# A change to a kernel

A Trainium2 kernel in Tile. Each change is traced through the code before it is run; then its result is given, and at the end why.

## The inputs

From the reference program:

~~~python
D_MODEL = 1024
BATCH = 1
SEQ = 1024
DEPTH = 1
DEC_BATCH = 8
DEC_SEQ = 8
PAST_LEN = 8192
PAGE_SIZE = 128
SSD_EXPAND = 2
SSD_WIDTH = SSD_EXPAND * D_MODEL
SSD_HEAD_DIM = 64
SSD_HEADS = SSD_WIDTH // SSD_HEAD_DIM
SSD_GROUPS = 8
SSD_HEADS_PER_GROUP = SSD_HEADS // SSD_GROUPS
SSD_STATE = 128
SSD_CONV = 4
SSD_CHUNK = 128
SSD_CONV_DIM = SSD_WIDTH + 2 * SSD_GROUPS * SSD_STATE
S5_WIDTH = D_MODEL
S5_GROUP_SIZE = 16
S5_GROUPS = S5_WIDTH // S5_GROUP_SIZE
S5_STATE = 64
DT_MIN = 0.001
DT_MAX = 0.1
NORM_EPS = 1e-6
PROJ_SIZES = (SSD_WIDTH, SSD_CONV_DIM, SSD_HEADS, S5_WIDTH, S5_WIDTH, D_MODEL, D_MODEL)
PROJ_DIM = sum(PROJ_SIZES)
kernel_name = 'hybrid_ssd_s5_gated_decode_step'
_first_inputs = setup_inputs
_narrow_inputs = setup_inputs
~~~

The reference program's inputs, by name, type and shape:

~~~text
x_prompt: float32 [1, 1024, 1024]
x_sample: float32 [8, 8, 1024]
state_conv: float32 [1, 8, 3, 4096]
state_ssm: float32 [1, 8, 32, 64, 128]
state_s5_re: float32 [1, 8, 64, 64]
state_s5_im: float32 [1, 8, 64, 64]
norm_w: float32 [1, 1024]
w_in: float32 [1, 1024, 10272]
conv_w: float32 [1, 4, 4096]
conv_b: float32 [1, 4096]
dt_bias: float32 [1, 32]
A_log: float32 [1, 32]
D_ssd: float32 [1, 32]
ssd_norm_w: float32 [1, 2048]
w_down_ssd: float32 [1, 2048, 1024]
lam_re: float32 [1, 64, 64]
lam_im: float32 [1, 64, 64]
log_dt: float32 [1, 64]
B_re: float32 [1, 64, 64, 16]
B_im: float32 [1, 64, 64, 16]
C_re: float32 [1, 64, 16, 64]
C_im: float32 [1, 64, 16, 64]
D_s5: float32 [1, 1024]
w_glu: float32 [1, 1024, 1024]
b_glu: float32 [1, 1024]
w_down_s5: float32 [1, 1024, 1024]
w_out: float32 [1, 1024, 1024]
final_norm_w: float32 [1024]
~~~

## The kernel

This version passes the check below. Parts that the changes do not touch are left out, as marked.

~~~python
import math
from contextlib import ExitStack
import numpy as np
import concourse.bacc as bacc
import concourse.bass as bass
import concourse.tile as tile
from concourse import mybir
from concourse.bass_utils import run_bass_kernel_spmd
F32 = mybir.dt.float32
F32R = mybir.dt.float32r
I32 = mybir.dt.int32
AF = mybir.ActivationFunctionType
ALU = mybir.AluOpType
MUL, ADD, SUB, MAX, MIN = ALU.mult, ALU.add, ALU.subtract, ALU.max, ALU.min
P = 128
TOK = 1088
BLOCKS = ((0, 512), (512, 288), (800, 288))
HALF, QTR = 544, 272
RAW = 4
RATE_S5, RATE_SSD = 1.45, 1.5
WARM = 8
EPS = 1e-6
NOSYNC = mybir.DependencyInfo(mybir.DependencyClass.NoSync, mybir.DependencyReason.DATA)
NEG = -1e30
W_GLU, W_DS5, W_DSSD, W_OUT = 80, 88, 96, 112
C_ID, C_TRI, C_NEG, C_STRI, C_SNEG, C_SBLK, C_SB8, C_EYE, C_ONE, C_R4 = 0, 128, 256, 384, 448, 512, 576, 584, 600, 728
NCONST = 732
K_NW, K_CW, K_CB, K_SNW, K_BG, K_DS, K_D5, K_DTB, K_AL, K_FW = 0, 8, 136, 168, 184, 192, 208, 216, 248, 280
NPACK = 288
class Ordered:
    def __init__(self, tc, engine):
        self.tc, self.engine, self.last = tc, engine, None
    def __getattr__(self, name):
        f = getattr(self.engine, name)
        def call(*args, **kw):
            ins = f(*args, **kw).ins
            if self.last is not None:
                self.tc.add_manual_dep(ins, self.last.name, NOSYNC, reason="order")
            self.last = ins
        return call
class Kernel:
    def __init__(self, ctx, tc, a):
        self.ctx, self.tc, self.a, self.nc = ctx, tc, a, tc.nc
        self.n = 0
        self.pe = Ordered(tc, tc.nc.tensor)
        self.sync0 = Ordered(tc, tc.nc.sync)
        self.side = []
        self.credit = 0.0
    def pool(self, name, side=None, **kw):
        p = self.tc.tile_pool(name=name, bufs=1, side=side, reuse_waits="tile", **kw)
        return p
    def name(self, s):
        self.n += 1
        return f"{s}_{self.n}"
    def t(self, pool, shape, tag, bufs=1, dt=F32):
        return pool.tile(shape, dt, tag=tag, bufs=bufs, name=self.name(tag))
    def mm(self, *args, **kw):
        self.pe.matmul(*args, **kw)
    def tr(self, *args):
        self.pe.transpose(*args)
    def psum(self, tag):
        bufs = {"d": 3, "t": 2, "y": 2, "s": 1}[tag]
        return self.pp.tile([P, 512], F32, tag=tag, bufs=bufs, name=self.name("ps" + tag))
    def rsqrt_steps(self, pool, v, shape, tag, V):
        y = self.t(pool, shape, tag + "y")
        w = self.t(pool, shape, tag + "w")
        V.tensor_scalar(y.bitcast(I32), v.bitcast(I32), 1, None, op0=ALU.logical_shift_right)
        yield y
# ... lines 69 to 72 left out
        for _ in range(3):
# ... lines 74 to 78 left out
            yield y
    def rsqrt(self, pool, v, shape, tag, V=None):
        for y in self.rsqrt_steps(pool, v, shape, tag, V or self.nc.vector):
            pass
        return y
    def weights(self, idx, sync=None, S=None, V=None, width=P):
        nc = self.nc
        raw = self.t(self.wp, [P, 8, width], "raw", 2)
        hi = self.t(self.wp, [P, 8, width], "whi", 2, F32R)
        lo = self.t(self.wp, [P, 8, width], "wlo", 2, F32R)
        (sync or nc.sync).dma_start(raw, self.a["wt"][idx] if idx is not None else self.a["wdt"])
        if S is None:
            self.split((hi, lo, raw), nc.scalar, nc.vector)
        return hi, lo, raw
    @staticmethod
    def split(w, S, V):
        hi, lo, raw = w
        S.copy(hi, raw)
        V.tensor_tensor(lo, raw, hi.bitcast(F32), op=SUB)
    def dense(self, idx, xh, xl, evac, width=P, blocks=BLOCKS, w=None):
        wh, wl, _ = w or self.weights(idx, width=width)
        n = 8
        for bi, (b0, nb) in enumerate(blocks):
            ps = self.psum("d")
            for k in range(n):
                for j, (l, m) in enumerate(((wh, xh), (wl, xh), (wh, xl))):
                    self.mm(ps[:width, :nb], l[:, k % 8], m[k][:, b0:b0 + nb],
                            start=k == 0 and j == 0, stop=k == n - 1 and j == 2)
            evac(bi, b0, nb, ps[:width, :nb])
            yield
    def drive(self, main, rate=0.0):
        for _ in main:
            self.credit += rate
            while self.credit >= 1:
                self.credit -= 1
                self.stage()
    def stage(self):
        while self.side:
            try:
                next(self.side[0])
                return True
            except StopIteration:
                self.side.pop(0)
        return False
    def flush(self):
        while self.stage():
            pass
        self.credit = 0.0
    def cmul(self, E, tmp, shape, ore, oim, ar, ai, br, bi, tag="cm"):
        for o, x, y, op in ((ore, br, bi, SUB), (oim, bi, br, ADD)):
            t1 = self.t(tmp, shape, tag + "1")
            t2 = self.t(tmp, shape, tag + "2")
            E.tensor_tensor(t1, ar, x, op=MUL)
            E.tensor_tensor(t2, ai, y, op=MUL)
            E.tensor_tensor(o, t1, t2, op=op)
    def setup(self):
        nc, ctx = self.nc, self.ctx
        self.cp = ctx.enter_context(self.pool("const", side="left"))
        self.wp = ctx.enter_context(self.pool("weights", side="left"))
        self.sg = ctx.enter_context(self.pool("stage", side="left"))
        self.pp = ctx.enter_context(self.pool("psum", space=bass.MemoryType.PSUM))
        self.dp = ctx.enter_context(self.tc.tile_pool(name="dram", bufs=1, space=bass.MemoryType.DRAM))
        self.cn = self.t(self.cp, [P, NCONST], "cn")
        self.pk = self.t(self.cp, [P, NPACK], "pk")
        cn = self.cn
        self.ident = cn[:, C_ID:C_ID + P]
        self.tri = cn[:, C_TRI:C_TRI + P]
        self.neg = cn[:, C_NEG:C_NEG + P]
        self.ones = cn[:, C_ONE:C_ONE + P]
        self.d = {}
        for nm, sh in (("cs", [32, TOK]), ("yz", [16, P, TOK]), ("ssq", [8, TOK]), ("rs", [8, TOK]),
                       ("sz5", [8, P, TOK]), ("ta", [8, P, TOK]), ("tb", [8, P, TOK]), ("mb", [8, P, TOK])):
            self.d[nm] = [self.dp.tile(sh[1:], F32, tag=f"{nm}{i}", name=f"d_{nm}{i}") for i in range(sh[0])] \
                if len(sh) == 3 else self.dp.tile(sh, F32, tag=nm, name=f"d_{nm}")
    def zt(self):
        return self.t(self.sg, [P, 512], "zt", 3)
    def norm_in(self, tiles, dst):
        nc, a, pk = self.nc, self.a, self.pk
        V, S, G = Ordered(self.tc, nc.vector), Ordered(self.tc, nc.scalar), Ordered(self.tc, nc.gpsimd)
        sync = self.sync0
        self.hh = [self.t(self.hp, [P, TOK], f"hh{k}", dt=F32R) for k in range(8)]
        self.hl = [self.t(self.hp, [P, TOK], f"hl{k}", dt=F32R) for k in range(8)]
        ws, bank, raw = {}, {}, {}
        W = HALF // 4
        nw = lambda k: pk[:, K_NW + k:K_NW + k + 1]
        sl = lambda h: slice(HALF * h, HALF * h + HALF)
        part = lambda h, b: slice(HALF * h + QTR * b, HALF * h + QTR * b + QTR)
        def weight(j, cuts=(0, 8)):
            ws[j] = [self.t(self.wp, [P, 8, P], tag, 2, dt) for tag, dt in (("whi", F32R), ("wlo", F32R), ("raw", F32))]
            for k in zip(cuts, cuts[1:]):
                sync.dma_start(ws[j][2][:, slice(*k)], a["wt"][tiles[j]][:, slice(*k)])
                yield
        def weight_split(j, k0, k1):
            wh, wl, wr = (x[:, k0:k1] for x in ws[j])
            S.copy(wh, wr)
            V.tensor_tensor(wl, wr, wh.bitcast(F32), op=SUB)
        def product(j, h, k):
            wh, wl, _ = ws[j]
            for b in range(2):
                if k == 0:
                    bank[j, h, b] = self.psum("tdyddtyd"[4 * h + 2 * (j % 2) + b])
                for i, (l, m) in enumerate(((wh, self.hh), (wl, self.hh), (wh, self.hl))):
                    self.mm(bank[j, h, b][:, :QTR], l[:, k], m[k][:, part(h, b)], start=k + i == 0, stop=k == 7 and i == 2)
        def pair(j, h, lag):
            for k in range(8 + lag):
                if k < 8:
                    product(j, h, k)
                if k >= lag:
                    product(j + 1, h, k - lag)
                for jj, kk in ((j, k), (j + 1, k - lag)):
                    if kk == 7:
                        for b in range(2):
                            ps = bank[jj, h, b][:, :QTR]
                            if jj < RAW:
                                raw[jj, h, b] = self.t(p0, [P, QTR], "z", 12)
                                S.copy(raw[jj, h, b], ps)
                            else:
                                self.silu_evac(dst[jj], HALF * h + QTR * b, ps)
                yield
        def some(g, n):
            for _ in range(n):
                next(g, None)
        with ExitStack() as st:
            p0 = st.enter_context(self.pool("p0", side="left"))
            wu = self.t(p0, [P, P], "wu")
            G.memset(wu, 0.0)
            on = self.t(p0, [P, 32], "on")
            G.memset(on, 1.0)
            acc = [self.psum("s"), None]
            for _ in range(WARM):
                self.mm(acc[0][:, :P], wu, wu, start=True, stop=True)
            xr, sq, half = {}, {}, {}
            rsb = self.t(p0, [P, TOK], "rsb")
            def load(h, k):
                xr[h, k] = self.t(p0, [P, HALF], "x", 16)
                sync.dma_start(xr[h, k], a["xt"][:, k, sl(h)])
            def split_hi(k, h):
                S.activation(self.hh[k][:, sl(h)], xr[h, k], AF.Copy, scale=nw(k))
            def split_lo(k, h):
                V.scalar_tensor_tensor(self.hl[k][:, sl(h)], xr[h, k], nw(k), self.hh[k][:, sl(h)].bitcast(F32), op0=MUL, op1=SUB)
            def square(k, h, E):
                t = sq[h, k] = self.t(p0, [P, HALF], "sq", 6)
                if E is S:
                    S.activation(t, xr[h, k], AF.Square)
                else:
                    E.tensor_tensor(t, xr[h, k], xr[h, k], op=MUL)
            def add(k, h):
                if k == 0 and h:
                    acc[h] = self.psum("s")
                for j in range(4):
                    self.mm(acc[h][32 * j:32 * j + 32, :W], on, sq[h, k][:, W * j:W * j + W], start=k == 0, stop=k == 7)
            def norms(h):
                v = self.t(p0, [P, W], "v", 2)
                V.tensor_scalar(v, acc[h][:, :W], 1.0 / 1024, EPS, op0=MUL, op1=ADD)
                rs = self.rsqrt(p0, v, [P, W], "r", V)
                half[h] = self.t(p0, [P, 4, W], "ex", 2)
                V.tensor_tensor(half[h], rs.unsqueeze(1).to_broadcast([P, 4, W]),
                                self.cn[:, C_R4:C_R4 + 4].unsqueeze(2).to_broadcast([P, 4, W]), op=MUL)
            def spread(h, b):
                ps = self.psum("s")
                self.mm(ps[:, :QTR], self.ones, half[h][:, 2 * b:2 * b + 2].rearrange("p j w -> p (j w)"), start=True, stop=True)
                S.copy(rsb[:, part(h, b)], ps[:, :QTR])
            def gates(h, js):
                for j in js:
                    for b in range(2):
                        z, th = raw[j, h, b], self.t(p0, [P, QTR], "th", 2)
                        G.tensor_tensor(z, z, rsb[:, part(h, b)], op=MUL)
                        S.activation(th, z, AF.Tanh, scale=0.5)
                        V.scalar_tensor_tensor(z, th, 1.0, z, op0=ADD, op1=MUL)
                        sync.dma_start(dst[j][:, part(h, b)], z)
            def finish(h):
                def scale(k):
                    (G if k % 2 else V).tensor_tensor(xr[h, k], xr[h, k], rsb[:, sl(h)], op=MUL)
                scale(0)
                scale(1)
                for k in range(8):
                    if k < 6:
                        scale(k + 2)
                    split_hi(k, h)
                    split_lo(k, h)
                    yield
            w0 = weight(0, (0, 2, 8))
            sync.dma_start(pk[:, :8], a["pk"][:, :8])
            next(w0)
            load(0, 0)
            next(w0)
            load(0, 1)
            some(weight(1), 1)
            for k in range(2, 8):
                load(0, k)
            sync.dma_start(self.cn, a["cn"])
            sync.dma_start(pk[:, 8:], a["pk"][:, 8:])
            for k in range(8):
                load(1, k)
            weight_split(0, 0, 2)
            split_hi(0, 0)
            split_lo(0, 0)
            weight_split(0, 2, 8)
            split_hi(1, 0)
            split_lo(1, 0)
            weight_split(1, 0, 8)
            for k in range(2, 8):
                split_hi(k, 0)
                split_lo(k, 0)
            for k in range(8):
                square(k, 0, S if k in (3, 5, 7) else G)
            for k in range(8):
                split_hi(k, 1)
                split_lo(k, 1)
            for k in range(6):
                square(k, 1, G)
            A = pair(0, 0, 2)
            some(A, 4)
            for k in range(8):
                some(A, 1)
                if k > 1:
                    add(k - 2, 0)
            some(A, 9)
            add(6, 0)
            add(7, 0)
            norms(0)
            some(weight(2), 1)
            some(weight(3), 1)
            A = pair(0, 1, 2)
            for k in range(10):
                some(A, 1)
                if k in (4, 5):
                    spread(0, k - 4)
                if k >= 6:
                    add(2 * k - 12, 1)
                    add(2 * k - 11, 1)
                if k == 6:
                    square(6, 1, S)
                    square(7, 1, S)
            some(A, 9)
            norms(1)
            weight_split(2, 0, 8)
            A = pair(2, 0, 4)
            gates(0, (0, 1))
            some(A, 1)
            weight_split(3, 0, 8)
            for k in range(1, 12):
                some(A, 1)
                if k in (5, 6):
                    spread(1, k - 5)
            some(A, 9)
            gates(1, (0, 1))
            gates(0, (2, 3))
            fA = finish(0)
            A = pair(2, 1, 4)
            for k in range(12):
                some(A, 1)
                some(fA, 1)
            some(A, 9)
            some(weight(4), 1)
            some(weight(5), 1)
            weight_split(4, 0, 8)
            gates(1, (2, 3))
            weight_split(5, 0, 8)
            for _ in finish(1):
                pass
        yield
        for h in range(2):
            yield from pair(4, h, 4)
    def decays(self, p):
        nc, pk, cn = self.nc, self.pk, self.cn
        V, S = nc.vector, nc.scalar
        cp = self.cp
        W = 288
        keep = lambda nm, w=W: self.t(cp, [P, w], nm)
        self.dt, self.ncs, self.dec = keep("dt"), keep("ncs"), keep("dec")
        self.etot, self.etots = keep("etot", 256), keep("etots", 256)
        if True:
            dts = self.t(p, [32, 1115], "xc", 8)
            b1, b2 = (self.t(p, [P, TOK], "ysb", 2) for _ in range(2))
            yield from self.dense(None, self.hh, self.hl,
                                  lambda bi, b0, nb, ps: S.copy(dts[:, b0:b0 + nb], ps), width=32)
            yield
            ps = self.psum("t")
            for c in range(9):
                n = P if c < 8 else 64
                self.tr(ps[:n, c * 32:(c + 1) * 32], dts[:, c * P:c * P + n], self.ident[:32, :32])
            dt = self.dt
# ... lines 362 to 364 left out
            s2, q, da = (b2[:, W * j:W * j + W] for j in range(3))
            nc.gpsimd.memset(v[64:, 256:], 0.0)
            V.tensor_tensor(v3(v)[:, :8], v3(ps[:, :W])[:, :8], bc(K_DTB)[:, :8], op=ADD)
            V.tensor_tensor(v[:64, 256:], ps[:64, 256:W], pk[:64, K_DTB:K_DTB + 32], op=ADD)
# ... lines 369 to 419 left out
    def conv_tile(self, p, idx, mt, out):
        nc = self.nc
        V, S, G = nc.vector, nc.scalar, nc.gpsimd
# ... lines 423 to 426 left out
        def evac(bi, b0, nb, ps):
            if bi < 2:
                S.copy(xp[:, 3 + b0:3 + b0 + nb], ps)
            else:
# ... lines 431 to 436 left out
                W = 1112
# ... lines 438 to 441 left out
                V.scalar_tensor_tensor(xc[:, :W], xp[:, :W], 1.0, xc[:, :W], op0=ADD, op1=MUL)
                out.append(xc)
        yield from self.dense(idx, self.hh, self.hl, evac)
    def gate_tile(self, p, idx, out):
        nc = self.nc
        sz = self.t(p, [P, TOK], "sz", 3)
        out.append(sz)
        def evac(bi, b0, nb, ps):
            th = self.zt()
            nc.scalar.activation(th[:, :nb], ps, AF.Tanh, scale=0.5)
            nc.vector.scalar_tensor_tensor(sz[:, b0:b0 + nb], th[:, :nb], 1.0, ps, op0=ADD, op1=MUL)
        yield from self.dense(idx, self.hh, self.hl, evac)
    def silu_evac(self, dst, b0, ps, sync=None):
        nc, nb = self.nc, ps.shape[1]
        th = self.zt()
        nc.scalar.activation(th[:, :nb], ps, AF.Tanh, scale=0.5)
        nc.vector.scalar_tensor_tensor(th[:, :nb], th[:, :nb], 1.0, ps, op0=ADD, op1=MUL)
        (sync or nc.sync).dma_start(dst[:, b0:b0 + nb], th[:, :nb])
    def silu_out(self, idx, dst):
        yield from self.dense(idx, self.hh, self.hl, lambda bi, b0, nb, ps: self.silu_evac(dst, b0, ps))
    def tanh_out(self, idx, dst):
        nc = self.nc
        def evac(bi, b0, nb, ps):
            th = self.zt()
            nc.scalar.activation(th[:, :nb], ps, AF.Tanh, scale=0.5)
            nc.sync.dma_start(dst[:, b0:b0 + nb], th[:, :nb])
        yield from self.dense(idx, self.hh, self.hl, evac)
    def ssd(self, p, g, xcs, szs):
        nc, a = self.nc, self.a
        V, S, G = nc.vector, nc.scalar, nc.gpsimd
# ... lines 472 to 478 left out
        def prepare(c):
            smp = c == 8
            L = 64 if smp else P
# ... lines 482 to 485 left out
            if smp:
                xs = []
                for src in (x0, x1, Bc, Cc):
                    d = self.t(p, [P, 64], "xsm", 4)
                    G.tensor_copy(d.rearrange("p (b t) -> p b t", t=8),
                                  src[:, 1027:].rearrange("p (b t) -> p b t", t=11)[:, :, :8])
                    xs.append(d)
            else:
                xs = [s[:, cl] for s in (x0, x1, Bc, Cc)]
            pt = self.psum("t")
# ... lines 496 to 498 left out
            m = self.t(p, [P, 4, L], "msk", 2)
            ng = self.cn[:64, C_SNEG:C_SNEG + 64] if smp else self.neg
            V.tensor_tensor(m[:L], ea[:L], ng.unsqueeze(1).to_broadcast([L, 4, L]), op=ADD)
            for h in range(4):
# ... lines 503 to 519 left out
        def outputs(c):
            L, hc, cl, xs, ea, m, bt, xdt, xd, bx = chunk[c]
            smp = c == 8
            if not smp:
# ... lines 524 to 526 left out
                if c == 0:
                    V.tensor_copy(new, sp[:, :256])
                else:
                    V.tensor_tensor(h4(new), h4(state[0]), self.etot[:, hc:hc + 4].unsqueeze(2).to_broadcast([P, 4, 64]), op=MUL)
                    V.tensor_tensor(new, new, sp[:, :256], op=ADD)
# ... lines 532 to 553 left out
        def round_(r):
            L, hc, cl, xs, ea, m, bt, xdt, xd, bx = chunk[8]
            for tag, b in (("s", 4 * r), ("t", 4 * r + 2)):
                sp = self.psum(tag)
                for j in range(2):
                    self.mm(sp[:, 256 * j:256 * j + 256], bx[:, b + j], xd[:64], start=True, stop=True)
                sv = s0[:, b:b + 2].rearrange("p b q -> p (b q)")
                V.tensor_tensor(sv, sv, sp, op=ADD)
        prepare(0)
        yield
        for c in range(9):
            if c < 8:
                prepare(c + 1)
                yield
            outputs(c)
            yield
        for q in range(2):
            V.scalar_tensor_tensor(ys[q], ys[q], 0.5, szs[q], op0=MUL, op1=MUL)
            nc.sync.dma_start(self.d["yz"][2 * g + q], ys[q])
            S.activation(szs[q], ys[q], AF.Square)
        for r in range(2):
            round_(r)
            yield
        nc.sync.dma_start(a["ssm_s"][g], s0)
        ps = self.psum("s")
        for j in range(4):
            for q in range(2):
                self.mm(ps[32 * j:32 * j + 32, :272], self.ones[:, :32], szs[q][:, 272 * j:272 * j + 272], start=q == 0, stop=q == 1)
        r = self.zt()[:, :272]
        S.copy(r, ps[:, :272])
        for j in range(4):
            nc.sync.dma_start(self.d["ssq"][g:g + 1, 272 * j:272 * j + 272], r[32 * j:32 * j + 1])
        yield
    def s5_params(self, p, px):
        nc, a = self.nc, self.a
        V, S, G = nc.vector, nc.scalar, nc.gpsimd
        prm = self.t(p, [P, 3, 32], "prm")
        self.sync0.dma_start(prm, a["s5p"])
        bp = self.t(px, [P, 2, 32, 16], "bp")
        self.sync0.dma_start(bp, a["s5b"])
        self.cp5 = self.t(p, [P, 2, 32, 16], "cp5")
        self.sync0.dma_start(self.cp5, a["s5c"])
        self.st0 = self.t(p, [P, 2, 32, 8], "st0")
        self.sync0.dma_start(self.st0, a["s5s"])
        tm = lambda nm, w=64: self.t(px, [P, w], nm)
        def exp(x, w, nm, want_m1):
            n, e, q = tm(nm + "n", w), tm(nm + "e", w), tm(nm + "q", w)
            V.tensor_scalar(x, x, -87.0, 88.0, op0=MAX, op1=MIN)
            big = 12582912.0 + 127.0
            V.tensor_scalar(n, x, 1.4426950408889634, big, op0=MUL, op1=ADD)
            V.tensor_scalar(e.bitcast(I32), n.bitcast(I32), 23, None, op0=ALU.logical_shift_left)
            V.tensor_scalar(n, n, big, None, op0=SUB)
            V.scalar_tensor_tensor(x, n, -0.693359375, x, op0=MUL, op1=ADD)
            V.scalar_tensor_tensor(x, n, 2.12194440e-4, x, op0=MUL, op1=ADD)
            V.tensor_scalar(q, x, 1.0 / 40320, None, op0=MUL)
            for c in (5040, 720, 120, 24, 6, 2):
                V.scalar_tensor_tensor(q, q, 1.0 / c, x, op0=ADD, op1=MUL)
            V.scalar_tensor_tensor(q, q, 1.0, x, op0=ADD, op1=MUL)
            V.tensor_tensor(q, q, e, op=MUL)
            m1 = None
            if want_m1:
                m1 = tm(nm + "m", w)
# ... lines 616 to 635 left out
        def reduce(x):
            n = tm("rn", 32)
            V.tensor_scalar(n, x, 1.0 / two_pi, 12582912.0, op0=MUL, op1=ADD)
            V.tensor_scalar(n, n, 12582912.0, None, op0=SUB)
            for c in (c1, c2, c3):
                V.scalar_tensor_tensor(x, n, -c, x, op0=MUL, op1=ADD)
# ... lines 642 to 646 left out
        V.tensor_scalar(h, ang, 0.5, None, op0=MUL)
        V.tensor_tensor(h2, h, h, op=MUL)
# ... lines 649 to 651 left out
        V.scalar_tensor_tensor(sn, sn, 1.0, h, op0=ADD, op1=MUL)
# ... lines 653 to 657 left out
        V.scalar_tensor_tensor(sin, cs, 1.0, sn, op0=ADD, op1=MUL)
        V.tensor_scalar(sin, sin, 2.0, None, op0=MUL)
        V.scalar_tensor_tensor(cm1, sn, -2.0, sn, op0=MUL, op1=MUL)
        V.tensor_scalar(cos, cm1, 1.0, None, op0=ADD)
        yield
        a_re, a_im = tm("a_re"), tm("a_im")
        V.tensor_tensor(a_re, mag, cos, op=MUL)
        V.tensor_tensor(a_im, mag, sin, op=MUL)
# ... lines 666 to 669 left out
        V.tensor_tensor(den, lr, lr, op=MUL)
        V.tensor_tensor(t2, li, li, op=MUL)
        V.tensor_tensor(den, den, t2, op=ADD)
# ... lines 673 to 677 left out
        cf = tm("cf")
        self.cmul(V, px, [P, 32], cf[:, :32], cf[:, 32:], m_re, a_im[:, :32], il[:, :32], il[:, 32:])
        b3 = lambda x, n=16: x.unsqueeze(2).to_broadcast([P, 32, n])
        yield
        self.bb = self.t(p, [P, 2, 32, 16], "bb")
        self.cmul(V, px, [P, 32, 16], self.bb[:, 0], self.bb[:, 1], b3(cf[:, :32]), b3(cf[:, 32:]), bp[:, 0], bp[:, 1])
        yield
        ap = self.ap = self.t(p, [P, 2, 32, 9], "ap")
# ... lines 686 to 690 left out
        for lo, n in ((1, 1), (2, 2), (4, 3)):
            self.cmul(V, px, [P, 32, n], ap[:, 0, :, lo + 1:lo + 1 + n], ap[:, 1, :, lo + 1:lo + 1 + n],
                      ap[:, 0, :, 1:1 + n], ap[:, 1, :, 1:1 + n], b3(ap[:, 0, :, lo], n), b3(ap[:, 1, :, lo], n))
        yield
# ... lines 695 to 704 left out
        for n in (1, 2, 4, 8):
            self.cmul(V, px, [P, 32, n], e1[:, 0, :, n:2 * n], e1[:, 1, :, n:2 * n], e1[:, 0, :, :n], e1[:, 1, :, :n],
                      b3(e1[:, 0, :, n - 1], n), b3(e1[:, 1, :, n - 1], n))
        yield
# ... lines 709 to 711 left out
        for lo, hi, n, o in ((1, 1, 1, 2), (1, 2, 1, 3), (2, 2, 1, 4), (1, 4, 3, 5)):
            self.cmul(V, px, [P, 32, n], e16[:, 0, :, o:o + n], e16[:, 1, :, o:o + n], e16[:, 0, :, lo:lo + n], e16[:, 1, :, lo:lo + n],
                      b3(e16[:, 0, :, hi], n), b3(e16[:, 1, :, hi], n))
        self.fin = self.t(p, [P, 2, 32, 9], "fin")
    def u_tile(self, p, i):
        nc = self.nc
        S = nc.scalar
        ub = self.t(p, [P, 8, 136], "ub", 1)
        def evac(bi, b0, nb, ps):
            npr = min(nb, 1024 - b0)
            S.copy(ub[:, :, 8 + b0 // 8:8 + (b0 + npr) // 8], ps[:, :npr].rearrange("p (c j) -> p j c", j=8))
            if npr < nb:
                S.copy(ub[:, :, 0:8], ps[:, npr:].rearrange("p (c j) -> p j c", j=8))
                nc.sync.dma_start(self.ud[i].rearrange("(j k) g c -> (k g) j c", j=8), ub)
        yield from self.dense(48 + i, self.hh, self.hl, evac)
    def s5(self, p):
        nc, a = self.nc, self.a
        V, S, G = nc.vector, nc.scalar, nc.gpsimd
        B = [dict() for _ in range(9)]
        def kernels(i):
# ... lines 732 to 734 left out
            gd = self.dp.tile([P, 240], F32, tag=f"gd{i}", name=f"d_gd{i}")
# ... lines 736 to 738 left out
            CA = self.t(p, [P, 2, 4, 9, 16], "CA", 2)
# ... lines 740 to 776 left out
        def inputs(i):
            b = B[i]
            ps4 = slice(4 * i, 4 * i + 4)
            U = b["U"] = self.t(p, [P, 8, 136], "U")
# ... lines 781 to 840 left out
        def run(g, n):
            for _ in range(n):
                next(g)
                yield
        ker = [kernels(i) for i in range(8)]
        next(ker[0])
        yield
        yield from run(ker[0], 1)
        for i in range(8):
            inp = inputs(i)
            next(inp)
            if i < 7:
                next(ker[i + 1])
            for _ in ker[i]:
                pass
# ... lines 856 to 865 left out
    def gelu_tile(self, p, i):
        nc = self.nc
        V, S = nc.vector, nc.scalar
        yl = self.t(p, [P, 8, 136], "yl", 2)
        nc.sync.dma_start(yl, self.yd[i].rearrange("(i k) g c -> (k g) i c", i=8))
        yg = self.t(p, [P, TOK], "yg", 1)
        S.activation(yg[:, :1024].rearrange("p (c j) -> p j c", j=8), yl[:, :, 8:], AF.Gelu_apprx_tanh)
        S.activation(yg[:, 1024:].rearrange("p (c j) -> p j c", j=8), yl[:, :, :8], AF.Gelu_apprx_tanh)
        S.copy(self.yh[i], yg)
        V.tensor_tensor(self.yl[i], yg, self.yh[i].bitcast(F32), op=SUB)
    def glu(self, p, gh, gl):
        nc, pk = self.nc, self.pk
        V, S, G = nc.vector, nc.scalar, nc.gpsimd
        bh = self.t(p, [P, 8], "bh")
        V.tensor_scalar(bh, pk[:, K_BG:K_BG + 8], 0.5, None, op0=MUL)
        for m in range(8):
            sz = self.t(p, [P, TOK], "sz", 2)
            nc.sync.dma_start(sz, self.d["sz5"][m])
            y = self.t(p, [P, TOK], "y", 1)
            G.tensor_tensor(y, self.yh[m].bitcast(F32), self.yl[m].bitcast(F32), op=ADD)
            G.tensor_tensor(sz, sz, y, op=MUL)
            def evac(bi, b0, nb, ps):
                sl = slice(b0, b0 + nb)
                t = self.zt()[:, :nb]
                S.activation(t, ps, AF.Tanh, scale=0.5, bias=bh[:, m:m + 1])
                V.scalar_tensor_tensor(t, t, 1.0, sz[:, sl], op0=ADD, op1=MUL)
                S.activation(gh[m][:, sl], t, AF.Copy, scale=0.25)
                V.scalar_tensor_tensor(gl[m][:, sl], t, 0.25, gh[m][:, sl].bitcast(F32), op0=MUL, op1=SUB)
            yield from self.dense(W_GLU + m, self.yh, self.yl, evac)
    def down_s5(self, gh, gl):
        nc = self.nc
        for m in range(8):
            def evac(bi, b0, nb, ps):
                sl = slice(b0, b0 + nb)
                tb = self.zt()[:, :nb]
                nc.sync.dma_start(tb, self.d["tb"][m][:, sl])
                nc.vector.scalar_tensor_tensor(tb, tb, 1.0, ps, op0=ADD, op1=MUL)
                nc.sync.dma_start(self.d["mb"][m][:, sl], tb)
            yield from self.dense(W_DS5 + m, gh, gl, evac)
    def group_norms(self, p):
        nc = self.nc
        V = nc.vector
        v = self.t(p, [P, 68], "gv")
        flat = lambda d: d.rearrange("g t -> (g t)").rearrange("(p c) -> p c", c=68)
        nc.sync.dma_start(v, flat(self.d["ssq"]))
        V.tensor_scalar(v, v, 1.0 / 256, EPS, op0=MUL, op1=ADD)
        r = self.rsqrt(p, v, [P, 68], "gn")
        nc.sync.dma_start(flat(self.d["rs"]), r)
    def yn_block(self, p, t0, hs, ls):
        nc = self.nc
        V, S = nc.vector, nc.scalar
        for k in range(16):
            if k % 2 == 0:
                rb = self.t(p, [P, HALF], "rb", 2)
                nc.sync.dma_start(rb, self.d["rs"][k // 2:k // 2 + 1, t0:t0 + HALF].partition_broadcast(P).rearrange("p o t -> p (o t)"))
            yz = self.t(p, [P, HALF], "yz", 3)
            nc.sync.dma_start(yz, self.d["yz"][k][:, t0:t0 + HALF])
            V.scalar_tensor_tensor(yz, yz, self.pk[:, K_SNW + k:K_SNW + k + 1], rb, op0=MUL, op1=MUL)
            h, l = self.t(p, [P, HALF], "ynh", 16, F32R), self.t(p, [P, HALF], "ynl", 16, F32R)
            S.copy(h, yz)
            V.tensor_tensor(l, yz, h.bitcast(F32), op=SUB)
            hs.append(h)
            ls.append(l)
            yield
    def down_ssd(self, p, t0, yn, mh, ml):
        nc = self.nc
        V, S = nc.vector, nc.scalar
        for m in range(8):
            ta, mb = self.t(p, [P, HALF], "ta", 2), self.t(p, [P, HALF], "mb", 2)
            nc.sync.dma_start(ta, self.d["ta"][m][:, t0:t0 + HALF])
            nc.sync.dma_start(mb, self.d["mb"][m][:, t0:t0 + HALF])
            ps = [self.psum("d") for _ in range(2)]
            for half in range(2):
                wh, wl, _ = self.weights(W_DSSD + 2 * m + half)
                for q in range(2):
                    qs = slice(QTR * q, QTR * q + QTR)
                    for k in range(8):
                        yh, yl = (c[8 * half + k][:, qs] for c in yn)
                        for j, (l, r) in enumerate(((wh, yh), (wl, yh), (wh, yl))):
                            self.mm(ps[q][:, :QTR], l[:, k], r, start=half + k + j == 0, stop=half == 1 and k == 7 and j == 2)
                    if half == 1:
                        V.scalar_tensor_tensor(ta[:, qs], ta[:, qs], 1.0, ps[q][:, :QTR], op0=ADD, op1=MUL)
                        V.tensor_tensor(ta[:, qs], ta[:, qs], mb[:, qs], op=ADD)
                        S.activation(mh[m][:, qs], ta[:, qs], AF.Copy, scale=0.5)
                        V.scalar_tensor_tensor(ml[m][:, qs], ta[:, qs], 0.5, mh[m][:, qs].bitcast(F32), op0=MUL, op1=SUB)
                    yield
    def out_proj(self, p, t0, mh, ml, last):
        nc, a = self.nc, self.a
        V, S, G = nc.vector, nc.scalar, nc.gpsimd
        xo = [self.t(p, [P, 8, QTR], "xo", 2) for _ in range(2)]
        for q in range(2):
            nc.sync.dma_start(xo[q], a["xt"][:, :, t0 + QTR * q:t0 + QTR * q + QTR])
        acc = [None, None]
        W = QTR // 4
        todo = []
        def add(q, m, sq):
            if m == 0:
                acc[q] = self.psum("y")
            for j in range(4):
                self.mm(acc[q][32 * j:32 * j + 32, :W], self.ones[:, :32], sq[:, W * j:W * j + W], start=m == 0, stop=m == 7)
        def finish(q):
            v = self.t(p, [P, W], "fv", 2)
            V.tensor_scalar(v, acc[q][:, :W], 1.0 / 1024, EPS, op0=MUL, op1=ADD)
            rs = self.rsqrt(p, v, [P, W], "fr")
            ex = self.t(p, [P, 4, W], "fx")
            V.tensor_tensor(ex, rs.unsqueeze(1).to_broadcast([P, 4, W]),
                            self.cn[:, C_R4:C_R4 + 4].unsqueeze(2).to_broadcast([P, 4, W]), op=MUL)
            yield
            rp = self.psum("t")
            self.mm(rp[:, :QTR], self.ones, ex.rearrange("p j w -> p (j w)"), start=True, stop=True)
            rc = self.zt()
            S.copy(rc[:, :QTR], rp[:, :QTR])
            for i in (5, 0, 1, 2, 6, 3, 4, 7):
                fw, o = self.pk[:, K_FW + i:K_FW + i + 1], xo[q][:, i]
                if i < 5:
                    V.scalar_tensor_tensor(o, o, fw, rp[:, :QTR], op0=MUL, op1=MUL)
                else:
                    G.tensor_scalar(o, o, fw, 1.0, op0=MUL, op1=MUL)
                    G.tensor_tensor(o, o, rc[:, :QTR], op=MUL)
                nc.sync.dma_start(a["y"][:, i, t0 + QTR * q:t0 + QTR * q + QTR], o)
        ws = {}
        order = [(m, q) for m in range(8) for q in range(2)]
        if last:
            order[12:] = [(6, 0), (7, 0), (6, 1), (7, 1)]
        for m, q in order:
            if m not in ws:
                ws[m] = self.weights(W_OUT + m)
            def evac(_, b0, nb, ps):
                o = xo[q][:, m]
                V.tensor_tensor(o, o, ps, op=ADD)
                sq = self.zt()
                S.activation(sq[:, :nb], o, AF.Square)
                if todo:
                    add(*todo.pop())
                todo.append((q, m, sq))
            yield from self.dense(None, mh, ml, evac, blocks=((QTR * q, QTR),), w=ws[m])
            if last and (m, q) == (6, 1):
                first = finish(0)
                next(first)
        if last:
            for _ in first:
                pass
        def end():
            add(*todo.pop())
            for q in (1,) if last else (0, 1):
                f = finish(q)
                next(f)
                yield
                for _ in f:
                    pass
        self.ending = end()
    def build(self):
        nc, a = self.nc, self.a
        self.setup()
        right, left = ExitStack(), ExitStack()
        self.hp = right.enter_context(self.pool("hT", side="right"))
        self.ud = [self.dp.tile([P, 8, 136], F32, tag=f"ud{i}", name=f"d_ud{i}") for i in range(8)]
        self.yd = [self.dp.tile([P, 8, 136], F32, tag=f"yd{i}", name=f"d_yd{i}") for i in range(8)]
        p = left.enter_context(self.pool("s5", side="left"))
        start = self.norm_in([56 + m for m in range(6)], self.d["sz5"])
        next(start)
        with ExitStack() as sx:
            self.side = [self.s5_params(p, sx.enter_context(self.pool("s5x", side="left")))]
            self.drive(start, 0.5)
            for m in range(6, 8):
                self.drive(self.silu_out(56 + m, self.d["sz5"][m]), 1.0)
            self.flush()
        py = left.enter_context(self.pool("s5y", side="left"))
        for i in range(8):
            if i == 1:
                self.side = [self.s5(py)]
            self.drive(self.u_tile(py, i), RATE_S5)
        for m in range(8):
            self.drive(self.tanh_out(64 + m, self.d["ta"][m]), RATE_S5)
        self.flush()
        left.close()
        self.cst = self.t(self.cp, [P, 32, 8, 3], "cst")
        nc.sync.dma_start(self.cst, a["cst"])
        self.cwh = self.t(self.cp, [P, 160], "cwh")
        nc.vector.tensor_scalar(self.cwh, self.pk[:, K_CW:K_CW + 160], 0.5, None, op0=MUL)
        p = left.enter_context(self.pool("ssd", side="left"))
        self.cso = self.t(p, [P, 32, 9, 3], "cso")
        dec = self.decays(p)
        for _ in range(3):
            next(dec)
        self.side = [dec]
        for g in range(8):
            xcs, szs = [], []
            for j in range(4):
# ... lines 1055 to 1057 left out
            self.flush()
            self.side = [self.ssd(p, g, xcs, szs)]
        nc.sync.dma_start(a["conv"], self.cso)
        for m in range(5):
            self.drive(self.tanh_out(72 + m, self.d["tb"][m]), RATE_SSD)
        self.flush()
        left.close()
        p = left.enter_context(self.pool("y5", side="left"))
        self.yh = [self.t(p, [P, TOK], f"yh{k}", dt=F32R) for k in range(8)]
        self.yl = [self.t(p, [P, TOK], f"yl{k}", dt=F32R) for k in range(8)]
        with ExitStack() as st:
            p = st.enter_context(self.pool("y5x", side="left"))
            for k in range(8):
                self.gelu_tile(p, k)
            for m in range(5, 8):
                self.drive(self.tanh_out(72 + m, self.d["tb"][m]))
        right.close()
        pg = right.enter_context(self.pool("y5g", side="right"))
        gh = [self.t(pg, [P, TOK], f"gh{k}", dt=F32R) for k in range(8)]
        gl = [self.t(pg, [P, TOK], f"gl{k}", dt=F32R) for k in range(8)]
        with ExitStack() as st:
            self.drive(self.glu(st.enter_context(self.pool("glu", side="left")), gh, gl))
        left.close()
        p = left.enter_context(self.pool("yn", side="left"))
        self.group_norms(p)
        yn = [], []
        self.side = [self.yn_block(p, 0, *yn)]
        self.drive(self.down_s5(gh, gl), 0.75)
        self.flush()
        right.close()
        pr = right.enter_context(self.pool("out", side="right"))
        for b in range(2):
            mh = [self.t(pr, [P, HALF], f"mh{k}", dt=F32R) for k in range(8)]
            ml = [self.t(pr, [P, HALF], f"ml{k}", dt=F32R) for k in range(8)]
            self.drive(self.down_ssd(pr, HALF * b, yn, mh, ml), 0.34)
            self.flush()
            if b == 0:
                yn = [], []
                self.side = [self.yn_block(p, HALF, *yn)]
            self.drive(self.out_proj(pr, HALF * b, mh, ml, b == 1), 1.1 * (b == 0))
            self.flush()
            self.side = [self.ending]
        self.flush()
        right.close()
        left.close()
def _consts():
    c = np.zeros((P, NCONST), np.float32)
# ... lines 1105 to 1110 left out
    same = j[:, None] // 8 == j[None, :] // 8
# ... lines 1112 to 1120 left out
_PERM = (np.arange(8)[:, None, None] * 128 + np.arange(8)[None, None, :] * 16 + np.arange(16)[None, :, None]).reshape(-1)
def _tiles(w):
    K, M = w.shape
    return w.reshape(K // P, P, M // P, P).transpose(2, 1, 0, 3)
def _pairs(v):
    r = v.reshape((32, 2) + v.shape[1:])
    return np.ascontiguousarray(r.transpose((1, 2, 0) + tuple(range(3, r.ndim))).reshape((P, 32) + v.shape[2:]))
def host_in(x_prompt, x_sample, state_conv, state_ssm, state_s5_re, state_s5_im, norm_w, w_in,
# ... lines 1129 to 1133 left out
    for g in range(8):
        for c0 in (2048 + 256 * g, 2048 + 256 * g + 128, 4096 + 128 * g, 5120 + 128 * g, 256 * g, 256 * g + 128):
            cols.append(np.arange(c0, c0 + 128))
    cols += [6176 + _PERM, 7200 + _PERM, np.arange(8224, 10272)]
    wi = _tiles(w[:, np.concatenate(cols)])
# ... lines 1139 to 1166 left out
_OUTS = {"y": (P, 8, TOK), "conv": (P, 32, 9, 3), "ssm_p": (8, P, 256), "ssm_s": (8, P, 8, 256), "s5o": (P, 2, 32, 9)}
def host_out(r):
    y = np.asarray(r["y"]).transpose(2, 1, 0).reshape(TOK, 1024)
    cv = np.asarray(r["conv"]).transpose(2, 3, 1, 0).reshape(9, 3, 4096)
    sp = np.asarray(r["ssm_p"]).transpose(0, 2, 1).reshape(1, 1, 32, 64, P)
    ss = np.asarray(r["ssm_s"]).transpose(2, 0, 3, 1).reshape(1, 8, 32, 64, P)
    s5 = np.asarray(r["s5o"]).reshape(2, 64, 2, 32, 9).transpose(2, 4, 3, 0, 1).reshape(2, 9, 64, 64)
    c = np.ascontiguousarray
    return (c(y[:1024].reshape(1, 1024, 1024)), c(y[1024:].reshape(8, 8, 1024)), c(cv[:1][None]), c(sp),
            c(s5[0, 8:][None]), c(s5[1, 8:][None]), c(cv[1:][None]), c(ss), c(s5[0, :8][None]), c(s5[1, :8][None]))
def build(tc, nc, a, **kw):
    with ExitStack() as ctx:
        Kernel(ctx, tc, a).build(**kw)
def kernel(**inputs):
    arrays = {k: np.ascontiguousarray(v) for k, v in host_in(**inputs).items()}
    nc = bacc.Bacc("TRN2", target_bir_lowering=False, num_devices=1)
    a = {k: nc.dram_tensor(k, v.shape, mybir.dt.from_np(v.dtype), kind="ExternalInput").ap() for k, v in arrays.items()}
    for k, s in _OUTS.items():
        a[k] = nc.dram_tensor(k, s, F32, kind="ExternalOutput").ap()
    with tile.TileContext(nc) as tc:
        build(tc, nc, a)
    r = run_bass_kernel_spmd(nc, [arrays], core_ids=[0])
    return host_out(r.results[0])
~~~

## The check

Each version is built for the chip and then run in the instruction-level simulator with its race detector on. The run must end, and the outputs must be finite and agree with the reference within bounds. A version can fail by a data race, a semaphore race, a deadlock, NaN or inf, wrong values, a read of memory that it has not written, or a refusal by the build. The simulator fills memory that was never written with NaN and refuses most reads of bytes that still belong to an earlier tile. Tile gives a tile its slot at its first write; tiles of one tag take their slots in the order in which the code first writes them, while other ready work may be reordered; a deadlock over slots is found when the kernel is built. The race detector takes semaphore waits and drains, with what follows from them, as order. Queue order serves between TensorE's matmuls and transposes, except in the row-tile case below; on another engine it does not order a compute instruction's write after an earlier compute instruction's read, whatever the distance. It also counts as data races, when nothing orders them, two engines on one PSUM bank and 32-partition quadrant, reads included; two matmuls from different row tiles of one tiling mode into one bank and quadrant; and two Pool instructions in which different Q7 cores both read or both write the same 16 partitions, the cores being counted from each operand's start partition. A wait on an engine's compute instruction covers its earlier compute instructions. Most reads of SBUF or PSUM bytes last written under another tensor's name are refused, padding included.

## Change 1, to the kernel above

~~~diff
--- before.py
+++ after.py
@@ -16,7 +16,7 @@
 TOK = 1088
 BLOCKS = ((0, 512), (512, 288), (800, 288))
 HALF, QTR = 544, 272
-RAW = 4
+RAW, SQ = 4, 5
 RATE_S5, RATE_SSD = 1.45, 1.5
 WARM = 8
 EPS = 1e-6
@@ -152,9 +152,9 @@
                 if len(sh) == 3 else self.dp.tile(sh, F32, tag=nm, name=f"d_{nm}")
     def zt(self):
         return self.t(self.sg, [P, 512], "zt", 3)
-    def norm_in(self, tiles, dst):
+    def norm_in(self, tiles, dst, V, params):
         nc, a, pk = self.nc, self.a, self.pk
-        V, S, G = Ordered(self.tc, nc.vector), Ordered(self.tc, nc.scalar), Ordered(self.tc, nc.gpsimd)
+        S, G = Ordered(self.tc, nc.scalar), Ordered(self.tc, nc.gpsimd)
         sync = self.sync0
         self.hh = [self.t(self.hp, [P, TOK], f"hh{k}", dt=F32R) for k in range(8)]
         self.hl = [self.t(self.hp, [P, TOK], f"hl{k}", dt=F32R) for k in range(8)]
@@ -190,7 +190,7 @@
                         for b in range(2):
                             ps = bank[jj, h, b][:, :QTR]
                             if jj < RAW:
-                                raw[jj, h, b] = self.t(p0, [P, QTR], "z", 12)
+                                raw[jj, h, b] = self.t(p0, [P, QTR], "z", 8)
                                 S.copy(raw[jj, h, b], ps)
                             else:
                                 self.silu_evac(dst[jj], HALF * h + QTR * b, ps)
@@ -217,7 +217,7 @@
             def split_lo(k, h):
                 V.scalar_tensor_tensor(self.hl[k][:, sl(h)], xr[h, k], nw(k), self.hh[k][:, sl(h)].bitcast(F32), op0=MUL, op1=SUB)
             def square(k, h, E):
-                t = sq[h, k] = self.t(p0, [P, HALF], "sq", 6)
+                t = sq[h, k] = self.t(p0, [P, HALF], "sq", SQ)
                 if E is S:
                     S.activation(t, xr[h, k], AF.Square)
                 else:
@@ -228,10 +228,10 @@
                 for j in range(4):
                     self.mm(acc[h][32 * j:32 * j + 32, :W], on, sq[h, k][:, W * j:W * j + W], start=k == 0, stop=k == 7)
             def norms(h):
-                v = self.t(p0, [P, W], "v", 2)
+                v = self.t(p0, [P, W], "v")
                 V.tensor_scalar(v, acc[h][:, :W], 1.0 / 1024, EPS, op0=MUL, op1=ADD)
                 rs = self.rsqrt(p0, v, [P, W], "r", V)
-                half[h] = self.t(p0, [P, 4, W], "ex", 2)
+                half[h] = self.t(p0, [P, 4, W], "sq", SQ)
                 V.tensor_tensor(half[h], rs.unsqueeze(1).to_broadcast([P, 4, W]),
                                 self.cn[:, C_R4:C_R4 + 4].unsqueeze(2).to_broadcast([P, 4, W]), op=MUL)
             def spread(h, b):
@@ -239,13 +239,20 @@
                 self.mm(ps[:, :QTR], self.ones, half[h][:, 2 * b:2 * b + 2].rearrange("p j w -> p (j w)"), start=True, stop=True)
                 S.copy(rsb[:, part(h, b)], ps[:, :QTR])
             def gates(h, js):
+                todo = []
                 for j in js:
                     for b in range(2):
-                        z, th = raw[j, h, b], self.t(p0, [P, QTR], "th", 2)
+                        z, th = raw[j, h, b], self.zt()[:, :QTR]
                         G.tensor_tensor(z, z, rsb[:, part(h, b)], op=MUL)
                         S.activation(th, z, AF.Tanh, scale=0.5)
-                        V.scalar_tensor_tensor(z, th, 1.0, z, op0=ADD, op1=MUL)
-                        sync.dma_start(dst[j][:, part(h, b)], z)
+                        todo.append((z, th, dst[j][:, part(h, b)]))
+                        if len(todo) > 1:
+                            gate(*todo.pop(0))
+                gate(*todo.pop())
+            def gate(z, th, out):
+                G.tensor_tensor(th, th, z, op=MUL)
+                G.tensor_tensor(z, z, th, op=ADD)
+                sync.dma_start(out, z)
             def finish(h):
                 def scale(k):
                     (G if k % 2 else V).tensor_tensor(xr[h, k], xr[h, k], rsb[:, sl(h)], op=MUL)
@@ -288,35 +295,34 @@
             for k in range(6):
                 square(k, 1, G)
             A = pair(0, 0, 2)
-            some(A, 4)
+            some(A, 2)
             for k in range(8):
                 some(A, 1)
-                if k > 1:
-                    add(k - 2, 0)
+                add(k, 0)
             some(A, 9)
-            add(6, 0)
-            add(7, 0)
             norms(0)
+            some(params, 4)
             some(weight(2), 1)
             some(weight(3), 1)
             A = pair(0, 1, 2)
             for k in range(10):
                 some(A, 1)
-                if k in (4, 5):
-                    spread(0, k - 4)
-                if k >= 6:
-                    add(2 * k - 12, 1)
-                    add(2 * k - 11, 1)
-                if k == 6:
+                if k in (6, 7):
+                    spread(0, k - 6)
+                if k >= 8:
+                    for kk in range(4):
+                        add(4 * k - 32 + kk, 1)
+                if k == 7:
                     square(6, 1, S)
                     square(7, 1, S)
+                    weight_split(2, 0, 8)
             some(A, 9)
             norms(1)
-            weight_split(2, 0, 8)
             A = pair(2, 0, 4)
             gates(0, (0, 1))
             some(A, 1)
             weight_split(3, 0, 8)
+            some(params, 4)
             for k in range(1, 12):
                 some(A, 1)
                 if k in (5, 6):
@@ -326,13 +332,14 @@
             gates(0, (2, 3))
             fA = finish(0)
             A = pair(2, 1, 4)
+            some(weight(4), 1)
+            some(weight(5), 1)
             for k in range(12):
                 some(A, 1)
                 some(fA, 1)
+                if k == 8:
+                    weight_split(4, 0, 8)
             some(A, 9)
-            some(weight(4), 1)
-            some(weight(5), 1)
-            weight_split(4, 0, 8)
             gates(1, (2, 3))
             weight_split(5, 0, 8)
             for _ in finish(1):
@@ -584,9 +591,9 @@
         for j in range(4):
             nc.sync.dma_start(self.d["ssq"][g:g + 1, 272 * j:272 * j + 272], r[32 * j:32 * j + 1])
         yield
-    def s5_params(self, p, px):
+    def s5_params(self, p, px, V):
         nc, a = self.nc, self.a
-        V, S, G = nc.vector, nc.scalar, nc.gpsimd
+        G = nc.gpsimd
         prm = self.t(p, [P, 3, 32], "prm")
         self.sync0.dma_start(prm, a["s5p"])
         bp = self.t(px, [P, 2, 32, 16], "bp")
@@ -1022,10 +1029,12 @@
         self.ud = [self.dp.tile([P, 8, 136], F32, tag=f"ud{i}", name=f"d_ud{i}") for i in range(8)]
         self.yd = [self.dp.tile([P, 8, 136], F32, tag=f"yd{i}", name=f"d_yd{i}") for i in range(8)]
         p = left.enter_context(self.pool("s5", side="left"))
-        start = self.norm_in([56 + m for m in range(6)], self.d["sz5"])
-        next(start)
+        V = Ordered(self.tc, nc.vector)
         with ExitStack() as sx:
-            self.side = [self.s5_params(p, sx.enter_context(self.pool("s5x", side="left")))]
+            params = self.s5_params(p, sx.enter_context(self.pool("s5x", side="left")), V)
+            start = self.norm_in([56 + m for m in range(6)], self.d["sz5"], V, params)
+            next(start)
+            self.side = [params]
             self.drive(start, 0.5)
             for m in range(6, 8):
                 self.drive(self.silu_out(56 + m, self.d["sz5"][m]), 1.0)
~~~

### Trace

1. The diff in order.
- `RAW, SQ = 4, 5`: a new constant for tag "sq".
- `norm_in` takes `V` and `params`; V is no longer made inside it.
- Tag "z" goes from 12 to 8 slots.
- `square`: tag "sq" goes from 6 slots to SQ = 5.
- `norms`: "v" goes from 2 slots to 1; `half[h]` moves from tag "ex" (2 slots) to tag "sq".
- `gates`: `th` comes from `zt()` (3 slots, stage pool); the final product moves from V to two G operations, one pair behind.
- First pair: `some(A, 2)`, then `add(k, 0)` once per trip; `some(params, 4)` follows `norms(0)`.
- Second pair: `spread(0, k - 6)` at k = 6, 7; four `add(.., 1)` calls at each of k = 8, 9; squares 6 and 7 and `weight_split(2, 0, 8)` at k = 7.
- A second `some(params, 4)`; `weight(4)`, `weight(5)` and the split of 4 move earlier.
- `s5_params` takes V; the name S is dropped there.
- `build` makes one ordered V and creates `params` before `start`.

2. Shape of `half[h]` in its new tag. It is [P, 4, W] with W = 544 // 4 = 136, so 544 floats, 2176 bytes, equal to a [P, HALF] square. The slot size does not change, and both uses fit it.

3. Order of first writes on tag "sq", numbered from 0. `for k in range(8): square(k, 0, ...)` gives tiles 0 to 7. `for k in range(6): square(k, 1, G)` gives tiles 8 to 13. `norms(0)` writes `half[0]`, tile 14. Then come `square(6, 1, S)` and `square(7, 1, S)`, tiles 15 and 16, and `half[1]`, tile 17.

4. Releases on that tag. Tile k of the first half is last read by `add(k, 0)`. Tile 8 + k is last read by `add(k, 1)`, for k up to 5. Tile 14 is last read by `spread(0, 1)`. Question: do five slots carry this sequence?
- Trips in the first half: tiles 0 to 4 take the five slots. Tile 5 needs `add(0, 0)`, which the PE issues on the first trip after `some(A, 2)`. It needs only tile 0, so it proceeds. Tiles 6 and 7 follow `add(1, 0)` and `add(2, 0)`.
- Middle: tiles 8 to 12 need five releases, `add(3, 0)` to `add(7, 0)`. All of these are in the first PE loop and need only tiles 3 to 7. By then tiles 8 to 12, which are sq[1,0] to sq[1,4], fill all five slots.
- Next: tile 13, sq[1,5], needs a sixth slot. The only readers that could release one are `add(0, 1)` to `add(4, 1)`.

5. Where `add(0, 1)` stands on the PE. Every matmul goes through `self.pe = Ordered(...)`, which adds a dependency on the previous PE instruction. In the second pair's loop the order is product at k = 6, `spread(0, 0)`; product at k = 7, `spread(0, 1)`; then at k = 8 `add(0, 1)` to `add(3, 1)`. So `add(0, 1)` cannot be scheduled before both spreads. The PSUM tag adds the same edge: `acc[h] = self.psum("s")` for h = 1 is first written there, tag "s" has one slot, and the spreads' `ps` tiles come before it in that tag.

6. What the spreads need. `spread(0, 0)` issues `self.mm(ps[:, :QTR], self.ones, half[0][:, 0:2]...)`. It reads `half[0]`, tile 14. Tile 14 gets its slot at its first write on V, after tile 13 in tag order. With tiles 8 to 14 to be placed in five slots, tiles 8 and 9 must both be released first, by `add(0, 1)` and `add(1, 1)`.
The chain closes: `half[0]` waits for `add(0, 1)` and `add(1, 1)`; these wait for `spread(0, 0)` by PE order; the spread waits for `half[0]`. This is a cycle.

7. Could reordering break the cycle? Other ready work may be reordered, but tiles of one tag keep the code's order, so `half[0]` cannot take a slot ahead of sq[1,4] or sq[1,5]. PE instructions cannot be swapped because of the manual dependencies. In the old code sq[1,0] to sq[1,5] filled exactly six slots and `half[0]` had its own tag "ex", so `spread(0, ..)` needed no release from `add(.., 1)`. Both conditions are gone. V stalls at the same point: `some(params, 4)` puts its work on the same ordered V behind `norms(0)`, so it offers no way out.

8. Tag "z" with 8 slots. Pair (0,0) writes 4 and pair (0,1) writes 4. The 4 of pair (2,0) are written from k = 7 on, after `gates(0, (0, 1))` has been emitted, whose DMAs free the first four. Pair (2,1) comes after `gates(1, (0, 1))` and `gates(0, (2, 3))`. Eight slots suffice there.

9. `gates` values. `th*z` and then `z + th*z` equals z(1 + tanh), the same as before. All operands are SBUF, legal for GpSimd, and each Q7 core works on its own 16 partitions in both operations. `todo` holds at most two entries against three "zt" slots, and `gate` of the older one is emitted before a third `zt()`. This closes.

10. Moved weight splits. `weight_split(2, 0, 8)` at k = 7 follows `product(0, 1, 7)` in the same trip, the last reader of the "whi"/"wlo" slots of tile 0. `weight_split(4, 0, 8)` at k = 8 follows `product(2, 1, 7)`. For their slots, their raw DMAs wait only for splits already emitted. No cycle arises from these.

11. `s5_params` loses S. Its printed lines use V and `self.sync0` only; some of its body is left out, so an S use there cannot be judged. "v" with one slot: `norms(1)` rewrites it after the `norms(0)` rsqrt has read it, all on V.

12. Weighing. The cycle of steps 4 to 6 holds on every schedule, since it rests on tag order, five slots and PE order only. Slots are assigned during the build, so it is met before any simulated value or race. The forecast is a deadlock over the "sq" slots, with `half[0]` waiting behind sq[1,0] to sq[1,5].

Verdict before the run: it deadlocks (chance of passing: 4 in 100).

### Result

The version deadlocked.

~~~text
DeadlockException: Deadlock detected!
Tile sq_58_288 (needed by I-289, InstTensorTensor from kernel.py::36) is waiting for a slot of tag 'sq' of pool 'p0' (bufs=5); all of that tag's slots are held by sq_53_278, sq_54_280, sq_55_282, sq_56_284, sq_57_286.
If the tiles on a line above must be live at the same time, raise bufs= for their tag or give some of them another tag.
  line 1195, in kernel: with tile.TileContext(nc) as tc:
~~~

## Trying a fix

Steps 4 to 6 found it: `sq_58` is tile 13, sq[1,5], with `bufs=5` held by `sq_53` to `sq_57`, sq[1,0] to sq[1,4]; `half[0]` queues behind it. A repair must place `half[0]` before sq[1,4]; moving two squares costs no slot.

~~~diff
--- before.py
+++ after.py
@@ -293,5 +293,5 @@
                 split_hi(k, 1)
                 split_lo(k, 1)
-            for k in range(6):
+            for k in range(4):
                 square(k, 1, G)
             A = pair(0, 0, 2)
@@ -302,4 +302,6 @@
             some(A, 9)
             norms(0)
+            for k in (4, 5):
+                square(k, 1, G)
             some(params, 4)
             some(weight(2), 1)
~~~

Four squares and `half[0]` now fill five slots exactly. `spread(0, 1)` and `add(0, 1)` to `add(2, 1)` release the four that squares 4 to 7 need, before `add(4, 1)` reads any of them; `half[1]` takes a later release. No space is added. The remaining risk is that s5x now coexists with p0 and its total rests partly on left-out lines, or that a left-out use of S in `s5_params` was hidden by nothing but the deadlock. Chance of passing: 77 in 100.

The patched version passed the check.

The pass confirms that two squares moved behind `norms(0)` open the cycle, and that the space fits; it was not run on a chip. The patch cures the fault, giving up squares 4 and 5 ahead of `half[0]`. "must place `half[0]` before sq[1,4]" is too strong: seven slots, or another tag for `half[0]`, also break the cycle. The doubt about "S in `s5_params`" was void, since instructions are ordered after that code has run.

## Why change 1 failed

The rule comes from the slot behaviour that the check states: tiles of one tag take their slots in the order of their first writes, so a tile that a release depends on may not queue behind a tile that needs this release.

Before the change, six slots held all six early second-half squares, and `half[0]` had its own tag "ex". The spreads therefore needed nothing from `add(0, 1)`, and the ordered PE could run them first.

On a chip. The build stops while the instructions are being ordered, so no program exists and nothing reaches a chip.

The trace in hindsight. Steps 4 to 6 decided it: seven tiles, sq[1,0] to sq[1,5] and `half[0]`, for five slots, with `add(0, 1)` behind the spreads on the PE. The build stopped one tile before `half[0]`, at sq[1,5], as the last line of step 4 implies. Step 11 left open a use of S in left-out lines of `s5_params`; the section above answers it. The patched version keeps the lines that steps 8 to 11 weigh, about "z", "zt", the moved splits and "v", and it passed.

To carry over. When a change shrinks a tag's slots or moves another tile into the tag, list its tiles in first-write order. For each tile that finds no free slot, check that the release it waits for depends neither on that tile nor on one queued behind it, whether through data, through another tag's slots or through an engine order fixed by manual dependencies.
